# A change to a kernel

A Trainium2 kernel in Tile for eight cores. Each change is traced through the code before it is run; then its result is given, and at the end why.

## The inputs

From the reference program:

~~~python
D_MODEL = 1024
BATCH = 1
SEQ = 512
DEPTH = 2
GRID_W = 64
CTX_LEN = 256
N_MIXERS = 2
EXPAND = 2
E_HY = EXPAND * D_MODEL
FILTER_EMB = 33
FILTER_WIDTH = 64
DECAY_TARGET = 1e-2
FAST_DECAY_PCT = 0.3
SLOW_DECAY_PCT = 1.5
MAX_DECAY = math.log(DECAY_TARGET) / FAST_DECAY_PCT
MIN_DECAY = math.log(DECAY_TARGET) / SLOW_DECAY_PCT
HEAD_DIM = 128
N_HEADS = (EXPAND * D_MODEL) // HEAD_DIM
N_KV = N_HEADS // 4
GROUP = N_HEADS // N_KV
QD = N_HEADS * HEAD_DIM
KVD = N_KV * HEAD_DIM
ROPE_AXIS_DIM = HEAD_DIM // 2
ROPE_THETA = 10000.0
Q_BLOCK = 128
EPS = 1e-6
kernel_name = "hybrid_hyena_gqa_prefix_dit"
_drawn_inputs = setup_float32
def setup_float32(seed: int = 0) -> dict:
    key = jax.random.key(0)
    ks = jax.random.split(key, 32)
    f32 = jnp.float32
    na = (DEPTH + 1) // 2
    nb = DEPTH // 2
    def nrm(k, shape, scale):
        return jax.random.normal(k, shape, f32) * scale
    return {
        "x": nrm(ks[0], (BATCH, SEQ, D_MODEL), 1.0),
        "c": nrm(ks[1], (BATCH, D_MODEL), 1.0),
        "ctx": nrm(ks[2], (BATCH, CTX_LEN, D_MODEL), 1.0),
        "c_ctx": nrm(ks[3], (D_MODEL,), 1.0),
        "norm_g": 1.0 + nrm(ks[4], (DEPTH, D_MODEL), 0.05),
        "ada_w": nrm(ks[5], (DEPTH, D_MODEL, 3 * D_MODEL), D_MODEL ** -0.5),
        "ada_b": nrm(ks[6], (DEPTH, 3 * D_MODEL), 0.02),
        "hy_w_in": nrm(ks[7], (na, D_MODEL, 4 * E_HY), D_MODEL ** -0.5),
        "hy_conv_w": nrm(ks[8], (na, 3, 3 * E_HY), 3 ** -0.5),
        "hy_conv_b": nrm(ks[9], (na, 3 * E_HY), 0.02),
        "hy_fw1": nrm(ks[10], (na, FILTER_EMB, FILTER_WIDTH), FILTER_EMB ** -0.5),
        "hy_fb1": nrm(ks[11], (na, FILTER_WIDTH), 0.02),
        "hy_fw2": nrm(ks[12], (na, FILTER_WIDTH, FILTER_WIDTH), FILTER_WIDTH ** -0.5),
        "hy_fb2": nrm(ks[13], (na, FILTER_WIDTH), 0.02),
        "hy_fw3": nrm(ks[14], (na, FILTER_WIDTH, FILTER_WIDTH), FILTER_WIDTH ** -0.5),
        "hy_fb3": nrm(ks[15], (na, FILTER_WIDTH), 0.02),
        "hy_fw4": nrm(ks[16], (na, FILTER_WIDTH, 2 * E_HY), FILTER_WIDTH ** -0.5),
        "hy_freq": 1.0 + nrm(ks[17], (na, FILTER_WIDTH), 0.05),
        "hy_d": nrm(ks[18], (na, E_HY), 0.5),
        "hy_w_out": nrm(ks[19], (na, E_HY, D_MODEL), E_HY ** -0.5),
        "at_w_in": nrm(ks[20], (nb, D_MODEL, 2 * QD + 2 * KVD), D_MODEL ** -0.5),
        "at_q_g": 1.0 + nrm(ks[21], (nb, HEAD_DIM), 0.05),
        "at_k_g": 1.0 + nrm(ks[22], (nb, HEAD_DIM), 0.05),
        "at_w_out": nrm(ks[23], (nb, QD, D_MODEL), QD ** -0.5),
    }
def setup_float32(seed=0):
    import zlib
    import numpy as np
    out = dict(_drawn_inputs(seed))
    spreads = {}
    factors = {'ctx': 3.006,
     'hy_conv_b': 4.311,
     'hy_fb1': 8.0,
     'hy_fb2': 8.0,
     'hy_fb3': 8.0,
     'hy_freq': 8.0,
     'at_q_g': 8.0,
     'at_k_g': 8.0}
    for name, (base, spread) in spreads.items():
        noise = np.random.default_rng([zlib.crc32(name.encode()), seed]).standard_normal(out[name].shape)
        drawn = base * np.exp(spread * noise) if base else spread * noise
        out[name] = __import__('jax').numpy.asarray(drawn.astype(out[name].dtype))
    for name, factor in factors.items():
        out[name] = (out[name] * factor).astype(out[name].dtype)
    return out
def setup_inputs():
    return {k: jnp.asarray(v).astype(jnp.bfloat16) for k, v in setup_float32(0).items()}
~~~

## The kernel

This version passes the check below. Parts that the changes do not touch are left out, as marked.

~~~python
import math
import numpy as np
import ml_dtypes
import concourse.bass as bass
from concourse import mybir
F32 = mybir.dt.float32
BF16 = mybir.dt.bfloat16
FP16 = mybir.dt.float16
ALU = mybir.AluOpType
AF = mybir.ActivationFunctionType
AX = mybir.AxisListType
GROUPS = [list(range(8))]
EPS = 1e-6
LENS = {"l": 512, "c": 256}
OWN = {"l": 64, "c": 32}
MAGIC = 12582912.0
TWO_PI = 6.283185
def input_shard_spec():
    a8 = ("core_a", "core_b", "hbm")
    return {
        "x": (None, a8, None),
        "ctx": (None, a8, None),
        "c": (None, a8),
        "c_ctx": (a8,),
        "ada_w": (None, a8, None),
    }
def _time_order(L):
    return np.concatenate([np.arange(0, L, 2), np.arange(1, L, 2)])
def _freq_order(L):
    lo = np.arange(L // 2)
    return np.concatenate([lo, L - 1 - lo])
def _consts():
# ... lines 33 to 37 left out
    for L in (512, 256):
# ... lines 39 to 45 left out
        mm = np.arange(L // 2) + 0.5
# ... lines 47 to 50 left out
        tl = np.linspace(0.0, 1.0, L, dtype=np.float32).astype(f8)
        dec.append(np.exp(-tl[t][:, None] * deltas[None]).reshape(L // 128, 128, 2048).transpose(1, 0, 2))
        ang = 2.0 * np.pi * np.arange(L) / L
        fr = np.linspace(1e-4, 15, 16, dtype=np.float32).astype(f8)
        z = np.concatenate([tl[:, None], np.cos(np.outer(ang, fr)), -np.sin(np.outer(ang, fr))], 1)
        zt.append(z[t].T)
    f16 = np.float16
    for i, L in ((0, 512), (2, 256)):
# ... lines 59 to 68 left out
    col = np.tile(np.arange(64), 8)
# ... lines 70 to 76 left out
def kernel(tc, ins, outs):
    nc = tc.nc
    K = _consts()
# ... lines 80 to 82 left out
    SYNC = mybir.DependencyInfo(mybir.DependencyClass.Sync, mybir.DependencyReason.DATA)
    from contextlib import ExitStack
    with ExitStack() as st:
# ... lines 86 to 92 left out
        def S(shape, dt, name):
            return sb.tile(shape, dt, name=name)
        def T(shape, dt, name):
            return cur_pool[0].tile(shape, dt, name=name)
        cnt = [0]
        def uniq(p):
            cnt[0] += 1
            return "%s%d" % (p, cnt[0])
        def W(shape, dt, tag, bufs=2):
            return cur_pool[0].tile(shape, dt, name=uniq(tag), tag=tag, bufs=bufs)
        def V16(tag, bufs=1):
            return W([128, 1024], FP16, tag, bufs)
        def V3(tag, a, b, bufs=1):
            return V16(tag, bufs)[:, 0:a * b].rearrange("p (a b) -> p a b", a=a)
        def PMM():
            return pp[0].tile([128, 512], F32, name=uniq("mm"), tag="mm", bufs=nmm[0])
        def PBIG():
            return pp[0].tile([128, 2, 512], F32, name=uniq("big"), tag="big", bufs=2)
        def PTP(dt=FP16):
            return pp[0].tile([128, 1024], dt, name=uniq("tp"), tag="tp", bufs=2)
        ET = mybir.EngineType
        st.enter_context(tc.manual_schedule(engines={ET.PE, ET.DVE, ET.Activation, ET.Pool, ET.SP}))
        def gather(every, mine, pattern, kw):
            with tc.collective(replica_groups=GROUPS, shared_outs=[every], sems=1) as cc:
                (recv,) = cc.sems
                inc = cc.remote_dma_broadcast_einops(every, mine, remote_sem=recv, **{kw: pattern})
                cc.wait_inc(recv, inc, acquire=[every])
        bq = []
        depth = [3]
        def bulk(out, in_, after=None):
            i = nc.sync.dma_start(out=out, in_=in_)
            d = depth[0]
            if len(bq) >= d:
                tc.add_manual_dep(i.ins, bq[-d].ins.name, SYNC, reason="pace loads")
            if after is not None:
                tc.add_manual_dep(i.ins, after.ins.name, SYNC, reason="pace loads")
            bq.append(i)
            return i
        warm = S([128, 4], F32, "warm")
        nc.vector.memset(warm[:], 0.0)
        xt = S([96, 1024], BF16, "xt")
        crow = T([2, 128], BF16, "crow")
# ... lines 135 to 144 left out
        NG, NB = 0, 16
        win = {}
        def load_win(seg, after=None):
            t = T([128, 8, 256], BF16, "win%d" % seg)
            bulk(t[:], ins["hy_w_in"][0, :, bass.ds(pid * 256 + seg * 2048, 256)].rearrange("(k p) n -> p k n", p=128), after)
            win[seg] = t
        nc.sync.dma_start(out=xt[0:64, :], in_=ins["x"][0, :, :])
        nc.scalar.dma_start(out=xt[64:96, :], in_=ins["ctx"][0, :, :])
# ... lines 153 to 155 left out
        nc.sync.dma_start(out=z2, in_=dram["z2"][:, :])
        nc.scalar.activation(out=warm[:, 0:2], in_=warm[:, 2:4], func=AF.Silu)
        nc.scalar.dma_start(out=crow[0:1, :], in_=ins["c"][:, :])
        nc.scalar.dma_start(out=crow[1:2, :], in_=ins["c_ctx"][:].unsqueeze(0))
# ... lines 160 to 168 left out
        NW, NV, ND = 0, 18, 24
# ... lines 170 to 189 left out
        def keep_warm(n):
            ps = PMM()
            for _ in range(n):
                nc.tensor.matmul(ps[:, 0:256], lhsT=zeros[:, 0:128], rhs=zeros[:], start=True, stop=True)
        def rsqrt(out, ss, n, p, w, name):
            v = S([128, w], F32, "v" + name)
            nc.vector.tensor_scalar(out=v[0:p, :], in0=ss, scalar1=1.0 / n, scalar2=EPS, op0=ALU.mult, op1=ALU.add)
            nc.gpsimd.tensor_tensor(out=out, in0=v[0:p, :], in1=mhalf[0:p, 0:w], op=ALU.pow)
        junk = S([128, 128], BF16, "junk")
        junk0 = W([128, 1536], FP16, "am", 1)[:, 0:1024]
        ss0 = S([96, 1], F32, "ss0")
        nc.scalar.activation(out=junk0[0:96, :], in_=xt[:], func=AF.Square, accum_out=ss0[:])
        nc.scalar.dma_start(out=fw1[:], in_=ins["hy_fw1"][0:1, :, :].to_broadcast([2, 33, 64]))
        nc.scalar.dma_start(out=rowsA[0:16, :], in_=ins["norm_g"][:, :].rearrange("i (k p) -> (i k) p", p=128))
# ... lines 204 to 206 left out
        dg0 = T([96, 96], FP16, "dg0")
        nc.vector.tensor_scalar(out=dg0[:], in0=id16[0:96, 0:96], scalar1=r0[:], scalar2=None, op0=ALU.mult)
        sc = S([128, 2], FP16, "sc")
        tp = PTP(BF16)
        nc.tensor.transpose(tp[:, 0:2], crow[:], idb[0:2, 0:2])
        nc.scalar.activation(out=sc[:], in_=tp[:, 0:2], func=AF.Silu)
        own = {}
        HO = {"l": (0, 64), "c": (64, 96)}
        pso = [PMM() for _ in range(3)]
        for k in range(8):
            nc.tensor.matmul(pso[k // 4][:, 64 * (k % 4):64 * (k % 4) + 64], lhsT=xt[0:64, 128 * k:128 * k + 128], rhs=dg0[0:64, 0:64], start=True, stop=True)
# ... lines 218 to 227 left out
        def hsl(s, k):
            if s == "l":
                return xl[k // 4][:, :, (k % 4) * 64:(k % 4) * 64 + 64]
            return xc[:, :, k * 32:k * 32 + 32]
# ... lines 232 to 234 left out
        def ada_mm(i):
            ps = PMM()
            for m in range(24):
                nc.tensor.matmul(ps[:, 2 * m:2 * m + 2], lhsT=adaw[i][:, 128 * m:128 * m + 128], rhs=sc[:], start=True, stop=True)
            return nc.scalar.copy(part[i][:], ps[:, 0:48])
        gb = [S([128, 8], F32, "adagb%d" % i) for i in range(2)]
        def ada_pre(i):
            nc.vector.scalar_tensor_tensor(out=gb[i][:], in0=colsA[:, NB + 24 * i + 8:NB + 24 * i + 16], scalar=1.0, in1=colsA[:, NG + 8 * i:NG + 8 * i + 8], op0=ALU.add, op1=ALU.mult)
        def ada_fin(i):
            ev = evs[i][:].rearrange("p r f -> p f r")
            md = S([128, 24, 2], F32, "adam%d" % i)
            mf = md[:].rearrange("p m v -> p (m v)")
            g = S([128, 8, 2], F32, "adag%d" % i)
            nc.vector.tensor_reduce(out=mf[:, 0:32], in_=ev[:, 0:32, :], axis=AX.X, op=ALU.add)
            nc.vector.tensor_tensor(out=g[:], in0=md[:, 8:16, :], in1=colsA[:, NG + 8 * i:NG + 8 * i + 8].unsqueeze(2).to_broadcast([128, 8, 2]), op=ALU.mult)
            nc.vector.tensor_tensor(out=md[:, 0:8, :], in0=md[:, 0:8, :], in1=colsA[:, NB + 24 * i:NB + 24 * i + 8].unsqueeze(2).to_broadcast([128, 8, 2]), op=ALU.add)
            nc.vector.tensor_tensor(out=g[:], in0=g[:], in1=gb[i][:].unsqueeze(2).to_broadcast([128, 8, 2]), op=ALU.add)
            return g, md
        def ada_gate(i, md):
            ev = evs[i][:].rearrange("p r f -> p f r")
            mf = md[:].rearrange("p m v -> p (m v)")
            nc.vector.tensor_reduce(out=mf[:, 32:48], in_=ev[:, 32:48, :], axis=AX.X, op=ALU.add)
            nc.vector.tensor_tensor(out=md[:, 16:24, :], in0=md[:, 16:24, :], in1=colsA[:, NB + 24 * i + 16:NB + 24 * i + 24].unsqueeze(2).to_broadcast([128, 8, 2]), op=ALU.add)
        part0 = ada_mm(0)
        with tc.collective(replica_groups=GROUPS, shared_outs=[evs[0][:], xl[0][:], xl[1][:], xc[:]], sems=4) as cc:
            ag = [(evs[0][:], part[0][:]), (xl[0][:], own["l"][0]), (xl[1][:], own["l"][1]), (xc[:], own["c"])]
            incs = [cc.remote_dma_broadcast_einops(o, i, remote_sem=s, repeat="R p f -> S p R f") for (o, i), s in zip(ag, cc.sems)]
            for (o, i), s, inc in zip(ag, cc.sems, incs):
                cc.wait_inc(s, inc, acquire=[o])
        def xt_turn():
            tp = PTP(BF16)
            for k in range(8):
                nc.tensor.transpose(tp[:, 96 * k:96 * k + 96], xt[:, 128 * k:128 * k + 128], idb[0:96, 0:96])
            return tp
# ... lines 269 to 272 left out
        for hf in range(2):
            nc.vector.tensor_scalar(out=bd1[:, 64 * hf:64 * hf + 64], in0=fw1[:], scalar1=z2[:, 384 + hf:385 + hf], scalar2=None, op0=ALU.mult)
        frq = T([128, 4], F32, "frq")
        nc.vector.tensor_scalar(out=frq[:, 0:1], in0=colsF[:, 0:1], scalar1=1.0 / (2.0 * math.pi), scalar2=None, op0=ALU.mult)
        nc.vector.tensor_tensor(out=frq[:, 1:4], in0=frq[:, 0:1].to_broadcast([128, 3]), in1=colsF[:, 1:4], op=ALU.mult)
        def fill_a():
            nc.vector.tensor_copy(out=colsA[:], in_=tpA[:, 0:64])
        fills = {0: (fill_a, lambda: ada_pre(0))}
        def sin_layer(ps, i, out):
            fa, fb = fills.get(i, (lambda: None, lambda: None))
            r = W([128, 384], F32, "sr", 1)
            m = W([128, 384], F32, "sm", 1)
            nc.vector.tensor_scalar(out=r[:], in0=ps, scalar1=frq[:, 0:1], scalar2=frq[:, i + 1:i + 2], op0=ALU.mult, op1=ALU.add)
            fa()
            nc.vector.tensor_scalar(out=m[:], in0=r[:], scalar1=MAGIC, scalar2=MAGIC, op0=ALU.add, op1=ALU.subtract)
            fb()
            nc.vector.tensor_tensor(out=r[:], in0=r[:], in1=m[:], op=ALU.subtract)
            nc.scalar.activation(out=m[:] if out is None else out, in_=r[:], func=AF.Sin, scale=TWO_PI)
            return m
        def mlp_mm(i, cur):
            ps = PMM()
            nc.tensor.matmul(ps[:, 0:384], lhsT=bd1[:] if i == 0 else bd23[:, i - 1, :], rhs=z2[:, 0:384] if i == 0 else cur[:], start=True, stop=True)
            return ps
        def mlp_act(i, ps):
            if i < 2:
                return sin_layer(ps[:, 0:384], i, None)
            sin_layer(ps[:, 0:384], i, h3[:])
            nc.vector.tensor_copy(out=hz[0:64, 0:1], in_=h3[0:64, 0:1])
            nc.vector.tensor_copy(out=hz[64:128, 0:1], in_=h3[64:128, 128:129])
        ps_l0 = mlp_mm(0, None)
        for hf in range(2):
            nc.vector.tensor_copy(out=bd23[64 * hf:64 * hf + 64, :, 64 * hf:64 * hf + 64], in_=fw23[64 * hf:64 * hf + 64, :, :])
# ... lines 305 to 321 left out
        VEC = {"l": 0, "c": 1}
# ... lines 323 to 335 left out
        for q in range(2):
            bulk(adaw[1][:, 1536 * q:1536 * q + 1536], ins["ada_w"][1, :, 1536 * q:1536 * q + 1536])
        wout = [S([128, 16, 1024], BF16, "wout0"), None]
        def load_wout(i, name, after=None):
            v = ins[name][0, :, :].rearrange("(r h p) d -> p h r d", p=128, h=2)
            w = wout[i][:].rearrange("p (r h) d -> p h r d", h=2)
            for h in range(2):
                for q in range(4):
                    bulk(w[:, h, 2 * q:2 * q + 2, :], v[:, h, 2 * q:2 * q + 2, :], after)
# ... lines 345 to 348 left out
        def load_qkv(after):
            depth[0] = 2
            bulk(wqkv[:, :, 0:256], aw[:, :, bass.ds(pid * 256, 256)], after)
            bulk(wqkv[:, :, 256:384], aw[:, :, bass.ds(kvp * 128 + 2048, 128)])
            bulk(wqkv[:, :, 384:512], aw[:, :, bass.ds(kvp * 128 + 2560, 128)])
            bulk(wz[:], aw[:, :, bass.ds(pid * 256 + 3072, 256)])
        def modulate(s):
            v_ = VEC[s]
            for k in range(8):
                sc1, sc2 = gsc0[:, k, v_:v_ + 1], md0[:, k, v_:v_ + 1]
                if s == "c":
                    nc.gpsimd.tensor_scalar(out=hsl(s, k), in0=hsl(s, k), scalar1=sc1, scalar2=sc2, op0=ALU.mult, op1=ALU.add)
                elif k not in (2, 6):
                    nc.vector.tensor_scalar(out=hsl(s, k), in0=hsl(s, k), scalar1=sc1, scalar2=sc2, op0=ALU.mult, op1=ALU.add)
                else:
                    nc.scalar.activation(out=hsl(s, k), in_=hsl(s, k), func=AF.Identity, scale=sc1, bias=sc2)
        SD = W([128, 3072], FP16, "sd", 1)[:].rearrange("p (t a b) -> p t a b", t=6, a=2)
        AM = W([128, 1536], FP16, "am", 1)[:].rearrange("p (t b) -> p t b", t=6)
        def filter_taps(tiles):
            out = []
            for t in tiles:
# ... lines 370 to 373 left out
                ps = pp[0].tile([128, 512], F32, name=uniq("tf"), tag="tp", bufs=2)
# ... lines 375 to 378 left out
            return out
        def filter_decay(tp_):
            for t, ps in tp_:
                nc.vector.tensor_tensor(out=SD[:, t, :, :], in0=ps[:].rearrange("p (a b) -> p a b", a=2),
                                        in1=dect[:, t, :].unsqueeze(1).to_broadcast([128, 2, 256]), op=ALU.mult)
        def filter_abs(tiles):
            for t in tiles:
                ab = W([128, 2, 256], FP16, "ab")
                nc.scalar.activation(out=ab[:], in_=SD[:, t, :, :], func=AF.Abs)
                nc.vector.tensor_tensor(out=AM[:, t, :], in0=ab[:, 0, :], in1=ab[:, 1, :], op=ALU.max)
        FOFF = {"l": 0, "c": 2048}
        NOFF = {"l": 2560, "c": 3584}
        SPEC = {}
        UD = {}
        def spectrum(s, fls=None):
            L = LENS[s]
            nk, nl = L // 128, L // 256
            t0 = 0 if s == "l" else 4
            if s not in SPEC:
                SPEC[s] = [T([128, nl, 2, 256], BF16, "Kr" + s), T([128, nl, 2, 256], BF16, "Ki" + s)]
            hk = nk // 2
            for fl in (range(nl) if fls is None else fls):
                for cs in range(2):
                    ps = PMM()
                    base = FOFF[s] + cs * nk * (L // 2)
                    nbase = NOFF[s] + cs * hk * (L // 2)
                    for hi in range(2):
                        for kt in range(nk):
                            if hi == 1 and (kt >= hk) == (cs == 0):
                                c0 = nbase + (kt % hk) * (L // 2) + fl * 128
                            else:
                                c0 = base + kt * (L // 2) + fl * 128
                            nc.tensor.matmul(ps[:, 256 * hi:256 * hi + 256], lhsT=filt[:, c0:c0 + 128], rhs=SD[:, t0 + kt, cs, :],
                                             start=(kt == 0), stop=(kt == nk - 1))
                    nc.scalar.copy(SPEC[s][cs][:, fl, :, :].rearrange("p a b -> p (a b)"), ps[:])
        def l1norm(s):
            L = LENS[s]
            nk = L // 128
            t0 = 0 if s == "l" else 4
            ps = PMM()
            for h in range(2):
                for kk in range(nk):
                    nc.tensor.matmul(ps[:, h:h + 1], lhsT=AM[:, t0 + kk, 128 * h:128 * h + 128], rhs=ones16[:, 0:1],
                                     start=(kk == 0), stop=(kk == nk - 1))
            il = T([128, 4], F32, "il" + s)
            nc.vector.tensor_scalar(out=il[:, 2:4], in0=ps[:, 0:2], scalar1=float(L) / 64.0, scalar2=None, op0=ALU.mult)
            nc.vector.reciprocal(il[:, 0:2], il[:, 2:4])
            dl = T([128, 2], F32, "dl" + s)
            nc.vector.scalar_tensor_tensor(out=dl[:], in0=il[:, 2:4], scalar=0.5, in1=colsB[:, ND:ND + 2], op0=ALU.mult, op1=ALU.mult)
            dd = T([128, 2, 128], FP16, "dd" + s)
            for h in range(2):
                nc.vector.tensor_scalar(out=dd[:, h, :], in0=id16, scalar1=dl[:, h:h + 1], scalar2=None, op0=ALU.mult)
            UD[s] = dd
            SPEC[s].append(il)
        def proj(s, seg, h):
            L = LENS[s]
            ps = PMM()
            for k in range(8):
                nc.tensor.matmul(ps[:, 0:L], lhsT=win[seg][:, k, 128 * h:128 * h + 128], rhs=hsl(s, k), start=(k == 0), stop=(k == 7))
            return ps
        def half(tag, L, bufs):
            return W([128, 512], FP16, tag, bufs)[:, 0:L]
        def conv_c(s, seg, ps2):
            L = LENS[s]
            o = [half("cv", L, 4) for _ in range(2)]
            for h in range(2):
                b = colsB[:, NV + 2 * seg + h:NV + 2 * seg + h + 1]
                nc.scalar.activation(out=o[h], in_=ps2[h][:, 0:L], func=AF.Identity, bias=b, scale=colsB[:, NW + 6 + 2 * seg + h:NW + 6 + 2 * seg + h + 1])
            return o
        def conv_s(s, seg, ps2, o):
            L = LENS[s]
            wc = [[colsB[:, NW + 6 * j + 2 * seg + h:NW + 6 * j + 2 * seg + h + 1] for j in range(3)] for h in range(2)]
            for h in range(2):
                nc.vector.scalar_tensor_tensor(out=o[h][:, 1:L], in0=ps2[h][:, 0:L - 1], scalar=wc[h][0], in1=o[h][:, 1:L], op0=ALU.mult, op1=ALU.add)
            for h in range(2):
                nc.vector.scalar_tensor_tensor(out=o[h][:, 0:L - 1], in0=ps2[h][:, 1:L], scalar=wc[h][2], in1=o[h][:, 0:L - 1], op0=ALU.mult, op1=ALU.add)
            return o
        def conv(s, seg, ps2):
            return conv_s(s, seg, ps2, conv_c(s, seg, ps2))
        HY = {}
        def make_u(s, x1, vv):
            L = LENS[s]
            H = L // 2
            u = [half("u", L, 2) for h in range(2)]
            eo = [half("eo", L, 2).rearrange("p (e t) -> p e t", e=2) for h in range(2)]
            for h in range(2):
                nc.vector.tensor_tensor(out=u[h], in0=x1[h], in1=vv[h], op=ALU.mult)
            for h in range(2):
                rev = u[h][:, 0:H][:, ::-1]
                nc.vector.tensor_tensor(out=eo[h][:, 0, :], in0=u[h][:, H:L], in1=rev, op=ALU.add)
                nc.vector.tensor_tensor(out=eo[h][:, 1, :], in0=u[h][:, H:L], in1=rev, op=ALU.subtract)
            HY[s] = [eo, eo]
        def turn_u(s):
            L = LENS[s]
            nm = L // 256
            eo = HY[s][1]
            eoT_ = V16("eoT")
            eoT = eoT_[:, 0:nm * 512].rearrange("p (e m c) -> p e m c", e=2, m=nm)
            tp = PTP()
            for h in range(2):
                for e in range(2):
                    for m in range(nm):
                        j = ((e * nm + m) * 2 + h) * 128
                        nc.tensor.transpose(tp[:, j:j + 128], eo[h][:, e, 128 * m:128 * m + 128], id16)
            nc.scalar.copy(eoT_[:, 0:nm * 512], tp[:, 0:nm * 512])
            HY[s][1] = eoT
        def gate_z(s, zb):
            L = LENS[s]
            sz = [half("sz", L, 2) for h in range(2)]
            for h in range(2):
                nc.scalar.activation(out=sz[h], in_=zb[h][:, 0:L], func=AF.Silu)
            return sz
        def gate_c(s, seg, ps2):
            L = LENS[s]
            o = [half("cx", L, 2) for _ in range(2)]
            for h in range(2):
                wc = [colsB[:, NW + 6 * j + 2 * seg + h:NW + 6 * j + 2 * seg + h + 1] for j in range(3)]
                b = colsB[:, NV + 2 * seg + h:NV + 2 * seg + h + 1]
                nc.scalar.activation(out=o[h], in_=ps2[h][:, 0:L], func=AF.Identity, bias=b, scale=wc[1])
                if h == 1 and s == "l":
                    continue
                ta = half("ta", L, 2)
                tb = half("ta", L, 2)
                nc.scalar.activation(out=ta[:, 1:L], in_=ps2[h][:, 0:L - 1], func=AF.Copy, scale=wc[0])
                nc.scalar.activation(out=tb[:, 0:L - 1], in_=ps2[h][:, 1:L], func=AF.Copy, scale=wc[2])
                nc.gpsimd.tensor_tensor(out=o[h][:, 1:L], in0=o[h][:, 1:L], in1=ta[:, 1:L], op=ALU.add)
                nc.gpsimd.tensor_tensor(out=o[h][:, 0:L - 1], in0=o[h][:, 0:L - 1], in1=tb[:, 0:L - 1], op=ALU.add)
            return o
        def gate_s(s, seg, ps2, o):
            L = LENS[s]
            wc = [colsB[:, NW + 6 * j + 2 * seg + 1:NW + 6 * j + 2 * seg + 2] for j in range(3)]
            nc.vector.scalar_tensor_tensor(out=o[1][:, 1:L], in0=ps2[1][:, 0:L - 1], scalar=wc[0], in1=o[1][:, 1:L], op0=ALU.mult, op1=ALU.add)
            nc.vector.scalar_tensor_tensor(out=o[1][:, 0:L - 1], in0=ps2[1][:, 1:L], scalar=wc[2], in1=o[1][:, 0:L - 1], op0=ALU.mult, op1=ALU.add)
        def gate(s, x0, sz):
            L = LENS[s]
            x0g = [half("x0g", L, 2) for h in range(2)]
            for h in range(2):
                nc.vector.tensor_tensor(out=x0g[h], in0=x0[h], in1=sz[h], op=ALU.mult)
            HY[s].append(x0g)
        def fft_fwd(s):
            L = LENS[s]
            nf, nm = L // 128, L // 256
            eoT = HY[s][1]
            Kr, Ki = SPEC[s][:2]
            fo = FOFF[s]
            Y = T([128, nf, 2, 256], BF16, "Y" + s)
            def fin_y(f, m1, m2):
                nc.vector.tensor_tensor(out=Y[:, f, 0, :], in0=m1[:, 0, :], in1=m2[:, 0, :], op=ALU.subtract)
                nc.vector.tensor_tensor(out=Y[:, f, 1, :], in0=m1[:, 1, :], in1=m2[:, 1, :], op=ALU.add)
            for f in range(nf):
                ps = PMM()
                for e in range(2):
                    for m in range(nm):
                        c0 = fo + e * nm * L + m * L + f * 128
                        nc.tensor.matmul(ps[:, 256 * e:256 * e + 256], lhsT=fwd[:, c0:c0 + 128], rhs=eoT[:, e, m, :], start=(m == 0), stop=(m == nm - 1))
                U = W([128, 2, 256], BF16, "U")
                nc.scalar.copy(U[:].rearrange("p a b -> p (a b)"), ps[:])
                m1 = W([128, 2, 256], BF16, "m1")
                m2 = W([128, 2, 256], BF16, "m2")
                nc.vector.tensor_tensor(out=m1[:], in0=U[:], in1=Kr[:, f % (nf // 2), f // (nf // 2), :].unsqueeze(1).to_broadcast([128, 2, 256]), op=ALU.mult)
                nc.vector.tensor_tensor(out=m2[:], in0=U[:, ::-1, :], in1=Ki[:, f % (nf // 2), f // (nf // 2), :].unsqueeze(1).to_broadcast([128, 2, 256]), op=ALU.mult)
                if f:
                    fin_y(f - 1, *mm_)
                mm_ = (m1, m2)
            fin_y(nf - 1, *mm_)
            HY[s].append(Y)
        def fft_out(s):
            L = LENS[s]
            HY[s].append([S([128, L], FP16, "g_%d%s" % (h, s)) for h in range(2)])
        def fft_inv(s, h):
            L = LENS[s]
            H = L // 2
            nf = L // 128
            eo, _, Y, x0g, g = HY[s]
            il = SPEC[s][2]
            fo = FOFF[s]
            ps = PMM()
            for e in range(2):
                for f in range(nf):
                    c0 = fo + e * nf * H + f * H
                    nc.tensor.matmul(ps[:, e * H:e * H + H], lhsT=Y[:, f, e, 128 * h:128 * h + 128], rhs=inv[:, c0:c0 + H], start=(e == 0 and f == 0), stop=False)
            nc.tensor.matmul(ps[:, 0:L], lhsT=UD[s][:, h, :], rhs=eo[h].rearrange("p e t -> p (e t)"), start=False, stop=True)
            ys = W([128, 512], FP16, "ys")
            nc.scalar.activation(out=ys[:, 0:L], in_=ps[:, 0:L], func=AF.Identity, scale=il[:, h:h + 1])
            yy = W([128, 512], FP16, "yy")
            nc.vector.tensor_tensor(out=yy[:, H:L], in0=ys[:, 0:H], in1=ys[:, H:L], op=ALU.add)
            nc.vector.tensor_tensor(out=yy[:, 0:H][:, ::-1], in0=ys[:, 0:H], in1=ys[:, H:L], op=ALU.subtract)
            HY[s + "_last"] = nc.vector.tensor_tensor(out=g[h][:], in0=yy[:, 0:L], in1=x0g[h], op=ALU.mult)
            return g
        def a2a_half(g, s, name):
            ev = S([128, 8, OWN[s]], FP16, name)
            gather(ev[:], g, "R p (S t) -> S p R t", "rearrange")
            return ev
        def out_half(ps, gA, w, s, h, ks=(0, 8)):
            n = OWN[s]
            for k in range(*ks):
                for r in range(8):
                    nc.tensor.matmul(ps[k // 4][:, (k % 4) * n:(k % 4) * n + n], lhsT=w[:, 2 * r + h, 128 * k:128 * k + 128], rhs=gA[:, r, :],
                                     start=(h == 0 and k % 4 == 0 and r == 0), stop=(h == 1 and k % 4 == 3 and r == 7))
        def res_tile(n):
            return sb.tile([128, 8, 64], FP16, name=uniq("res"), tag="res", bufs=2)[:, :, 0:n]
        def residual(ps, md, s, base, out):
            n = OWN[s]
            v_ = VEC[s]
            y = res_tile(n)
            for q in range(2):
                nc.vector.tensor_tensor(out=y[:, 4 * q:4 * q + 4, :], in0=ps[q][:, 0:4 * n].rearrange("p (k t) -> p k t", k=4), in1=md[:, 16 + 4 * q:20 + 4 * q, v_:v_ + 1].to_broadcast([128, 4, n]), op=ALU.mult)
            for q in range(2):
                nc.vector.tensor_tensor(out=out[:, 4 * q:4 * q + 4, :], in0=y[:, 4 * q:4 * q + 4, :], in1=base[:, 4 * q:4 * q + 4, :], op=ALU.add)
        X1 = {}
        def layer1_x(s, ps):
            n = OWN[s]
            o, e = HO[s]
            x1 = S([128, 8, n], FP16, "x1" + s)
            residual(ps, md0, s, xT[:, :, o:e], x1[:])
            sq = S([128, 8, n], BF16, "sq" + s)
            for q in range(2):
                nc.scalar.activation(out=sq[:, 4 * q:4 * q + 4, :], in_=x1[:, 4 * q:4 * q + 4, :], func=AF.Square)
            X1[s] = [x1, sq]
        def layer1_rms(s):
            n = OWN[s]
            v_ = VEC[s]
            x1, sq = X1[s]
            p2 = PMM()
            for k in range(8):
                nc.tensor.matmul(p2[0:n, 0:1], lhsT=sq[:, k, :], rhs=ones16[:, 0:1], start=(k == 0), stop=(k == 7))
            r = S([64, 1], F32, "r1" + s)
            rsqrt(r[0:n, :], p2[0:n, 0:1], 1024, n, 1, "n1" + s)
            return r, p2
        def layer1_xg(s):
            n = OWN[s]
            v_ = VEC[s]
            x1, sq = X1[s]
            xg = res_tile(n)
            nc.vector.tensor_tensor(out=xg, in0=x1[:], in1=gsc1[:, :, v_:v_ + 1].to_broadcast([128, 8, n]), op=ALU.mult)
            return xg
        def layer1_norm(s, r, p2, xg):
            n = OWN[s]
            v_ = VEC[s]
            dg = S([64, 64], FP16, "dg" + s)
            nc.vector.tensor_scalar(out=dg[0:n, 0:n], in0=id16[0:n, 0:n], scalar1=r[0:n, :], scalar2=None, op0=ALU.mult)
            p3 = p2[:, 64:128]
            nc.tensor.matmul(p3[:, 0:n], lhsT=ones16[0:n, :], rhs=dg[0:n, 0:n], start=True, stop=True)
            ho = [S([128, 4, n], FP16, "ho%d%s" % (q, s)) for q in range(2)]
            for q in range(2):
                nc.vector.tensor_tensor(out=ho[q][:], in0=xg[:, 4 * q:4 * q + 4, :], in1=p3[:, 0:n].unsqueeze(1).to_broadcast([128, 4, n]), op=ALU.mult)
            for q in range(2):
                X1[s + "_last"] = nc.vector.tensor_tensor(out=ho[q][:], in0=ho[q][:], in1=sh1[:, 4 * q:4 * q + 4, v_:v_ + 1].to_broadcast([128, 4, n]), op=ALU.add)
            ev = [S([128, 4, 8 * n], FP16, "h1%d%s" % (q, s)) for q in range(2)]
            with tc.collective(replica_groups=GROUPS, shared_outs=[ev[0][:], ev[1][:]], sems=2) as cc:
                inc = [cc.remote_dma_broadcast_einops(ev[q][:], ho[q][:], remote_sem=cc.sems[q], repeat="R p k t -> S p k (R t)") for q in range(2)]
                for q in range(2):
                    cc.wait_inc(cc.sems[q], inc[q], acquire=[ev[q][:]])
            return ev
        def proj2(s, seg):
            return [proj(s, seg, h) for h in range(2)]
        modulate("l")
        b1 = [PMM(), PMM()]
        for kh in range(2):
            for h in range(2):
                for k in range(4 * kh, 4 * kh + 4):
                    nc.tensor.matmul(b1[h][:], lhsT=win[1][:, k, 128 * h:128 * h + 128], rhs=hsl("l", k), start=(k == 0), stop=(k == 7))
        cur = mlp_act(1, ps_l1)
        nc.scalar.activation(out=w4c[:, 0, :], in_=w4[:, 1, :], func=AF.Copy, scale=-1.0)
        nc.scalar.copy(w4c[:, 1, :], w4[:, 1, :])
        modulate("c")
        tp = PTP(BF16)
        nc.tensor.transpose(tp[:, 0:26], rowsB[:], idb[0:26, 0:26])
        colsB = T([128, 26], F32, "colsB")
        nc.vector.tensor_copy(out=colsB[:], in_=tp[:, 0:26])
        ps_l2 = mlp_mm(2, cur)
        b2 = proj2("l", 2)
        x1_ = conv_c("l", 1, b1)
        mlp_act(2, ps_l2)
        conv_s("l", 1, b1, x1_)
        vv_ = conv_c("l", 2, b2)
        tf = filter_taps(range(2))
        filter_decay(tf)
        b0 = [proj("l", 0, 0)]
        conv_s("l", 2, b2, vv_)
        filter_abs(range(2))
        tf = filter_taps(range(2, 4))
        filter_decay(tf)
        b0.append(proj("l", 0, 1))
        x0_ = gate_c("l", 0, b0)
        make_u("l", x1_, vv_)
        spectrum("l", [0])
        turn_u("l")
        gate_s("l", 0, b0, x0_)
        filter_abs(range(2, 4))
        spectrum("l", [1])
        fft_fwd("l")
        b3 = proj2("l", 3)
        l1norm("l")
        sz = gate_z("l", b3)
        gate("l", x0_, sz)
        ada_gate(0, md0)
        ada_mm(1)
        gains = S([128, 2, 2, 128], FP16, "gains")
        sc_ = 128.0 ** -0.5
        nc.scalar.activation(out=gains[:, 0, 0, :], in_=gq[:, 0, :], func=AF.Copy, scale=sc_)
        nc.scalar.copy(gains[:, 0, 1, :], gq[:, 1, :])
        for hv in range(2):
            nc.scalar.copy(gains[:, 1, :, :].rearrange("p g (a b c) -> p g a b c", a=2, b=2)[:, :, :, hv, :],
                           gains[:, 0, :, :].rearrange("p g (a b c) -> p g a b c", a=2, b=2)[:, :, :, 1 - hv, :])
        gather(evs[1][:], part[1][:], "R p f -> S p R f", "repeat")
        fft_out("l")
        fft_inv("l", 0)
        gl = fft_inv("l", 1)
        load_qkv(HY["l_last"])
        gAl = [S([128, 8, 64], FP16, "gA%dl" % h) for h in range(2)]
        with tc.collective(replica_groups=GROUPS, shared_outs=[gAl[0][:], gAl[1][:]], sems=2) as cc:
            inc = [cc.remote_dma_broadcast_einops(gAl[h][:], gl[h][:], remote_sem=cc.sems[h], rearrange="R p (S t) -> S p R t") for h in range(2)]
            for h in range(2):
                cc.wait_inc(cc.sems[h], inc[h], acquire=[gAl[h][:]])
        tabs = S([128, 2, 4, 3, 128], FP16, "tabs")
        rope = rope_[:].rearrange("p (a t d) -> p a t d", a=2, t=4)
        for a in range(2):
            for hh in range(3):
                gi = 0 if hh < 2 else 1
                nc.gpsimd.tensor_tensor(out=tabs[:, a, :, hh, :], in0=rope[:, a, :, :],
                                        in1=gains[:, a, gi, :].unsqueeze(1).to_broadcast([128, 4, 128]), op=ALU.mult)
        bc1 = proj2("c", 1)
        cx1 = conv("c", 1, bc1)
        bc2 = proj2("c", 2)
        cvv = conv_c("c", 2, bc2)
        tf = filter_taps(range(4, 6))
        ada_pre(1)
        gsc1, md1 = ada_fin(1)
        ada_gate(1, md1)
        sh1 = S([128, 8, 2], FP16, "sh1")
        nc.vector.tensor_copy(out=sh1[:], in_=md1[:, 0:8, :])
        conv_s("c", 2, bc2, cvv)
        make_u("c", cx1, cvv)
        ps = [PMM(), PMM()]
        out_half(ps, gAl[0], wout[0], "l", 0)
        out_half(ps, gAl[1], wout[0], "l", 1)
        layer1_x("l", ps)
        bc0 = [proj("c", 0, 0)]
        rl = layer1_rms("l")
        xgl = layer1_xg("l")
        bc0.append(proj("c", 0, 1))
        h1l = layer1_norm("l", *rl, xgl)
        filter_decay(tf)
        filter_abs(range(4, 6))
        turn_u("c")
        spectrum("c")
        fft_fwd("c")
        bc3 = proj2("c", 3)
        cx0 = gate_c("c", 0, bc0)
        csz = gate_z("c", bc3)
        l1norm("c")
        gate("c", cx0, csz)
        fft_out("c")
        for h in range(2):
            gc = fft_inv("c", h)
        gAc = [S([128, 8, 32], FP16, "gA%dc" % h) for h in range(2)]
        with tc.collective(replica_groups=GROUPS, shared_outs=[gAc[0][:], gAc[1][:]], sems=2) as cc:
            inc = [cc.remote_dma_broadcast_einops(gAc[h][:], gc[h][:], remote_sem=cc.sems[h], rearrange="R p (S t) -> S p R t") for h in range(2)]
            for h in range(2):
                cc.wait_inc(cc.sems[h], inc[h], acquire=[gAc[h][:]])
        est.close()
        pst.close()
        pp[0] = st.enter_context(tc.psum_pool(name="psB", bufs=1, reuse_waits="tile"))
        nmm[0] = 2
        cur_pool[0] = st.enter_context(tc.sbuf_pool(name="late", bufs=1, reuse_waits="tile"))
        wout[1] = T([128, 16, 1024], BF16, "wout1")
        qT = T([128, 2, 512], FP16, "qT")
        kT = T([128, 768], FP16, "kT")
        V = T([128, 6, 128], FP16, "V")
        rq = T([128, 6, 4], F32, "rq")
        ssq = T([128, 6, 4], F32, "ssq")
        vsq = T([128, 6, 4], F32, "vsq")
        def head_rsqrt(t, a, b):
            nc.vector.tensor_scalar(out=vsq[:, t, a:b], in0=ssq[:, t, a:b], scalar1=1.0 / 128, scalar2=EPS, op0=ALU.mult, op1=ALU.add)
            nc.gpsimd.tensor_tensor(out=rq[:, t, a:b], in0=vsq[:, t, a:b], in1=mhalf[:, a:b], op=ALU.pow)
        def qkv_mm(tt, ps=None, ks=(0, 8)):
            if ps is None:
                ps = PMM() if tt % 2 == 0 else PBIG()[:, 0, :]
            for k in range(*ks):
                nc.tensor.matmul(ps[:], lhsT=h1l[k // 4][:, k % 4, 128 * tt:128 * tt + 128], rhs=wqkv[:, k, :], start=(k == 0), stop=(k == 7))
            return ps
        def qkv_ev(tt, ps):
            for hh in range(3):
                nc.scalar.activation(out=junk[:, 0:128], in_=ps[:, 128 * hh:128 * hh + 128], func=AF.Square, accum_out=ssq[:, tt, hh:hh + 1])
            p16 = W([128, 3, 128], FP16, "p16")
            nc.scalar.copy(p16[:].rearrange("p a b -> p (a b)"), ps[:, 0:384])
            nc.scalar.copy(V[:, tt, :], ps[:, 384:512])
            return p16
        def qkv_rope(tt, p16):
            head_rsqrt(tt, 0, 3)
            t1 = W([128, 3, 128], FP16, "t1")
            t2 = W([128, 3, 128], FP16, "t2")
            nc.vector.tensor_tensor(out=t1[:], in0=p16[:], in1=tabs[:, 0, tt, :, :], op=ALU.mult)
            v5 = lambda ap: ap.rearrange("p h (a b c) -> p (h a) b c", a=2, b=2)
            for half in range(2):
                nc.vector.tensor_tensor(out=v5(t2[:])[:, :, half, :], in0=v5(p16[:])[:, :, 1 - half, :], in1=v5(tabs[:, 1, tt, :, :])[:, :, half, :], op=ALU.mult)
            nc.vector.tensor_tensor(out=t1[:], in0=t1[:], in1=t2[:], op=ALU.add)
            kk = W([128, 128], FP16, "kk")
            nc.vector.tensor_scalar(out=kk[:], in0=t1[:, 2, :], scalar1=rq[:, tt, 2:3], scalar2=None, op0=ALU.mult)
            return t1, kk
        def qkv_turn(tt, t1, kk):
            tp = PTP()
            for hh in range(2):
                nc.tensor.transpose(tp[:, 128 * hh:128 * hh + 128], t1[:, hh, :], id16)
            nc.tensor.transpose(tp[:, 256:384], kk[:], id16)
            nc.scalar.copy(qT[:, :, 128 * tt:128 * tt + 128], tp[:, 0:256].rearrange("p (a b) -> p a b", a=2))
            nc.vector.tensor_copy(out=kT[:, 128 * tt:128 * tt + 128], in_=tp[:, 256:384])
        gz = T([128, 2, 512], FP16, "gz")
        def z_gate(h):
            ps = PMM()
            for k in range(8):
                nc.tensor.matmul(ps[:], lhsT=wz[:, k, 128 * h:128 * h + 128], rhs=h1l[k // 4][:, k % 4, :], start=(k == 0), stop=(k == 7))
            th = W([128, 512], FP16, "th")
            nc.scalar.activation(out=th[:], in_=ps[:], func=AF.Tanh, scale=0.5)
            nc.vector.scalar_tensor_tensor(out=gz[:, h, :], in0=th[:], scalar=1.0, in1=ps[:], op0=ALU.add, op1=ALU.mult)
        def ctx_mm(cc):
            ps = PMM()
            for k in range(8):
                nc.tensor.matmul(ps[:, 0:256], lhsT=h1c[k // 4][:, k % 4, 128 * cc:128 * cc + 128], rhs=wqkv[:, k, 256:512], start=(k == 0), stop=(k == 7))
            nc.scalar.activation(out=junk[:, 0:128], in_=ps[:, 0:128], func=AF.Square, accum_out=ssq[:, 4 + cc, 2:3])
            return ps
        def ctx_turn(ps2):
            v2 = lambda t: t[:, 4:6, 2]
            nc.vector.tensor_scalar(out=v2(vsq), in0=v2(ssq), scalar1=1.0 / 128, scalar2=EPS, op0=ALU.mult, op1=ALU.add)
            nc.gpsimd.tensor_tensor(out=v2(rq), in0=v2(vsq), in1=mhalf[:, 0:2], op=ALU.pow)
            for cc in range(2):
                nc.scalar.copy(V[:, 4 + cc, :], ps2[cc][:, 128:256])
            kc = [W([128, 128], FP16, "kc") for _ in range(2)]
            tp = PTP()
            for cc in range(2):
                nc.vector.scalar_tensor_tensor(out=kc[cc][:], in0=ps2[cc][:, 0:128], scalar=rq[:, 4 + cc, 2:3], in1=gains[:, 0, 1, :], op0=ALU.mult, op1=ALU.mult)
                nc.tensor.transpose(tp[:, 128 * cc:128 * cc + 128], kc[cc][:], id16)
            nc.scalar.copy(kT[:, 512:768], tp[:, 0:256])
        p0 = qkv_ev(0, qkv_mm(0))
        p1 = qkv_ev(1, qkv_mm(1))
        qk0 = qkv_rope(0, p0)
        ps = [PBIG()[:, 0, :], PMM()]
        out_half(ps, gAc[0], wout[0], "c", 0)
        out_half(ps, gAc[1], wout[0], "c", 1)
        layer1_x("c", ps)
        qkv_turn(0, *qk0)
        ps2 = qkv_mm(2, None, (0, 6))
        rc = layer1_rms("c")
        xgc = layer1_xg("c")
        qkv_mm(2, ps2, (6, 8))
        ps3 = qkv_mm(3, None, (0, 3))
        h1c = layer1_norm("c", *rc, xgc)
        load_wout(1, "at_w_out", X1["c_last"])
        qkv_mm(3, ps3, (3, 8))
        p2_ = qkv_ev(2, ps2)
        p3_ = qkv_ev(3, ps3)
        qk1 = qkv_rope(1, p1)
        z_gate(0)
        qkv_turn(1, *qk1)
        qk2 = qkv_rope(2, p2_)
        z_gate(1)
        nc.scalar.activation(out=warm[:, 0:2], in_=warm[:, 2:4], func=AF.Exp)
        pc = [ctx_mm(cc) for cc in range(2)]
        qkv_turn(2, *qk2)
        qk3 = qkv_rope(3, p3_)
        ctx_turn(pc)
        qkv_turn(3, *qk3)
        og = [T([128, 512], FP16, "og%d" % h) for h in range(2)]
        fin = T([128, 8, 64], BF16, "fin")
        tiles = [(h, tt) for h in range(2) for tt in range(4)]
        AT = {}
        def at_scores(i):
            h, tt = tiles[i]
            big = PBIG()
            s_ = big[:].rearrange("p a b -> p (a b)")[:, 0:768]
            q_ = qT[:, h, 128 * tt:128 * tt + 128]
            nc.tensor.matmul(s_[:, 0:512], lhsT=q_, rhs=kT[:, 0:512], start=True, stop=True)
            nc.tensor.matmul(s_[:, 512:768], lhsT=q_, rhs=kT[:, 512:768], start=True, stop=True)
            nm_ = W([128, 2], F32, "nm")
            nc.vector.tensor_reduce(out=nm_[:, 0:1], in_=s_, axis=AX.X, op=ALU.max, negate=True)
            AT[i] = (s_, nm_)
        def at_recip(i):
            P, sm = AT[i]
            rs = W([128, 1], F32, "rs_")
            nc.vector.reciprocal(rs[:], sm[:])
            AT[i] = (P, rs)
        def at_exp(i):
            h, tt = tiles[i]
            s_, nm_ = AT[i]
            nc.vector.tensor_tensor(out=nm_[:, 1:2], in0=nm_[:, 0:1], in1=rq[:, tt, h:h + 1], op=ALU.mult)
            P = W([128, 768], FP16, "P", 3)
            sm = W([128, 1], F32, "sm_", 3)
            nc.scalar.activation(out=P[:], in_=s_, func=AF.Exp, bias=nm_[:, 1:2], scale=rq[:, tt, h:h + 1], accum_out=sm[:])
            AT[i] = (P, sm)
        def at_norm(i):
            P, rs = AT[i]
            nc.vector.tensor_scalar(out=P[:], in0=P[:], scalar1=rs[:], scalar2=0.5, op0=ALU.mult, op1=ALU.mult)
        def at_turn(i):
            P, _ = AT[i]
            tp = PTP()
            for j in range(6):
                nc.tensor.transpose(tp[:, 128 * j:128 * j + 128], P[:, 128 * j:128 * j + 128], id16)
            PT = W([128, 768], FP16, "PT")
            nc.scalar.copy(PT[:], tp[:, 0:768])
            AT[i] = PT
        def at_values(i):
            h, tt = tiles[i]
            PT = AT[i]
            po = PMM() if i < 5 else PBIG()[:, 0, :]
            for j in range(6):
                nc.tensor.matmul(po[:, 0:128], lhsT=V[:, j, :], rhs=PT[:, 128 * j:128 * j + 128], start=(j == 0), stop=(j == 5))
            nc.vector.tensor_tensor(out=og[h][:, 128 * tt:128 * tt + 128], in0=po[:, 0:128], in1=gz[:, h, 128 * tt:128 * tt + 128], op=ALU.mult)
        oA = []
        yps = None
        for i in range(11):
            if i < 8:
                at_scores(i)
            if 1 <= i <= 8:
                at_recip(i - 1)
            if 2 <= i <= 9:
                at_turn(i - 2)
            if i < 8:
                at_exp(i)
            if 1 <= i <= 8:
                at_norm(i - 1)
            if i >= 3:
                at_values(i - 3)
            if i == 6:
                oA.append(a2a_half(og[0][:], "l", "oA0"))
            if i >= 8:
                if i == 8:
                    yps = [PMM(), PMM()]
                out_half(yps, oA[0], wout[1], "l", 0, ((0, 3), (3, 6), (6, 8))[i - 8])
        oA.append(a2a_half(og[1][:], "l", "oA1"))
        out_half(yps, oA[1], wout[1], "l", 1)
        residual(yps, md1, "l", X1["l"][0][:], fin[:])
        fo = [T([64, 512], BF16, "fo%d" % q) for q in range(2)]
        foA = [T([64, 8, 512], BF16, "foA%d" % q) for q in range(2)]
        ov = outs[0][0, :, :].rearrange("(r t) (h d) -> h t r d", r=8, h=2)
        for q in range(2):
# ... lines 915 to 917 left out
            nc.scalar.copy(fo[q][:], tp[0:64, 0:512])
        with tc.collective(replica_groups=GROUPS, shared_outs=[foA[0][:], foA[1][:]], sems=2) as cc:
            inc = [cc.remote_dma_broadcast_einops(foA[q][:], fo[q][:], remote_sem=cc.sems[q], repeat="R p f -> S p R f") for q in range(2)]
            for q in range(2):
                cc.wait_inc(cc.sems[q], inc[q], acquire=[foA[q][:]])
        for q in range(2):
            nc.sync.dma_start(out=ov[q], in_=foA[q][:])
~~~

## The check

Each version is built for the chip and then run in the instruction-level simulator with its race detector on. The run must end, and the outputs must be finite and agree with the reference within bounds. A version can fail by a data race, a semaphore race, a deadlock, NaN or inf, wrong values, a read of memory that it has not written, or a refusal by the build. The simulator fills memory that was never written with NaN and refuses most reads of bytes that still belong to an earlier tile. Tile gives a tile its slot at its first write; tiles of one tag take their slots in the order in which the code first writes them, while other ready work may be reordered; a deadlock over slots is found when the kernel is built.

## Change 1, to the kernel above

~~~diff
--- before.py
+++ after.py
@@ -488,10 +488,11 @@
             for h in range(2):
                 nc.scalar.activation(out=sz[h], in_=zb[h][:, 0:L], func=AF.Silu)
             return sz
-        def gate_c(s, seg, ps2):
-            L = LENS[s]
-            o = [half("cx", L, 2) for _ in range(2)]
-            for h in range(2):
+        def gate_c(s, seg, ps2, o=None, hs=(0, 1)):
+            L = LENS[s]
+            if o is None:
+                o = [half("cx", L, 2) for _ in range(2)]
+            for h in hs:
                 wc = [colsB[:, NW + 6 * j + 2 * seg + h:NW + 6 * j + 2 * seg + h + 1] for j in range(3)]
                 b = colsB[:, NV + 2 * seg + h:NV + 2 * seg + h + 1]
                 nc.scalar.activation(out=o[h], in_=ps2[h][:, 0:L], func=AF.Identity, bias=b, scale=wc[1])
@@ -715,19 +716,20 @@
         out_half(ps, gAl[1], wout[0], "l", 1)
         layer1_x("l", ps)
         bc0 = [proj("c", 0, 0)]
+        filter_decay(tf)
         rl = layer1_rms("l")
         xgl = layer1_xg("l")
+        cx0 = gate_c("c", 0, bc0, None, (0,))
+        filter_abs(range(4, 6))
         bc0.append(proj("c", 0, 1))
         h1l = layer1_norm("l", *rl, xgl)
-        filter_decay(tf)
-        filter_abs(range(4, 6))
+        gate_c("c", 0, bc0, cx0, (1,))
         turn_u("c")
         spectrum("c")
+        l1norm("c")
         fft_fwd("c")
         bc3 = proj2("c", 3)
-        cx0 = gate_c("c", 0, bc0)
         csz = gate_z("c", bc3)
-        l1norm("c")
         gate("c", cx0, csz)
         fft_out("c")
         for h in range(2):
@@ -786,7 +788,7 @@
             nc.vector.tensor_copy(out=kT[:, 128 * tt:128 * tt + 128], in_=tp[:, 256:384])
         gz = T([128, 2, 512], FP16, "gz")
         def z_gate(h):
-            ps = PMM()
+            ps = PBIG()[:, 0, :]
             for k in range(8):
                 nc.tensor.matmul(ps[:], lhsT=wz[:, k, 128 * h:128 * h + 128], rhs=h1l[k // 4][:, k % 4, :], start=(k == 0), stop=(k == 7))
             th = W([128, 512], FP16, "th")
@@ -810,35 +812,34 @@
                 nc.vector.scalar_tensor_tensor(out=kc[cc][:], in0=ps2[cc][:, 0:128], scalar=rq[:, 4 + cc, 2:3], in1=gains[:, 0, 1, :], op0=ALU.mult, op1=ALU.mult)
                 nc.tensor.transpose(tp[:, 128 * cc:128 * cc + 128], kc[cc][:], id16)
             nc.scalar.copy(kT[:, 512:768], tp[:, 0:256])
+        nc.scalar.activation(out=warm[:, 0:2], in_=warm[:, 2:4], func=AF.Exp)
         p0 = qkv_ev(0, qkv_mm(0))
         p1 = qkv_ev(1, qkv_mm(1))
         qk0 = qkv_rope(0, p0)
+        qk1 = qkv_rope(1, p1)
         ps = [PBIG()[:, 0, :], PMM()]
         out_half(ps, gAc[0], wout[0], "c", 0)
         out_half(ps, gAc[1], wout[0], "c", 1)
         layer1_x("c", ps)
         qkv_turn(0, *qk0)
-        ps2 = qkv_mm(2, None, (0, 6))
+        ps2 = qkv_mm(2, None, (0, 4))
         rc = layer1_rms("c")
         xgc = layer1_xg("c")
-        qkv_mm(2, ps2, (6, 8))
-        ps3 = qkv_mm(3, None, (0, 3))
+        qkv_mm(2, ps2, (4, 8))
         h1c = layer1_norm("c", *rc, xgc)
         load_wout(1, "at_w_out", X1["c_last"])
-        qkv_mm(3, ps3, (3, 8))
+        ps3 = qkv_mm(3)
         p2_ = qkv_ev(2, ps2)
         p3_ = qkv_ev(3, ps3)
-        qk1 = qkv_rope(1, p1)
-        z_gate(0)
         qkv_turn(1, *qk1)
         qk2 = qkv_rope(2, p2_)
+        z_gate(0)
+        qk3 = qkv_rope(3, p3_)
+        qkv_turn(2, *qk2)
+        pc = [ctx_mm(cc) for cc in range(2)]
         z_gate(1)
-        nc.scalar.activation(out=warm[:, 0:2], in_=warm[:, 2:4], func=AF.Exp)
-        pc = [ctx_mm(cc) for cc in range(2)]
-        qkv_turn(2, *qk2)
-        qk3 = qkv_rope(3, p3_)
+        qkv_turn(3, *qk3)
         ctx_turn(pc)
-        qkv_turn(3, *qk3)
         og = [T([128, 512], FP16, "og%d" % h) for h in range(2)]
         fin = T([128, 8, 64], BF16, "fin")
         tiles = [(h, tt) for h in range(2) for tt in range(4)]
~~~

### Trace

1. The diff, in order.
   - `gate_c` gains `o=None, hs=(0, 1)`. It touches tag `cx` (2 slots), tag `ta` (2 slots), Activation and Pool.
   - In the context Hyena section, `filter_decay(tf)` moves ahead of `layer1_rms("l")`. `gate_c` is split around `proj("c", 0, 1)` and `layer1_norm`. `filter_abs(range(4, 6))` moves up, and `l1norm("c")` moves before `fft_fwd("c")`. These touch tags `mm`, `tp`, `ab`, and tiles `SD`, `AM`.
   - `z_gate` takes its bank from `big` in place of `mm`.
   - In the attention prelude, the Exp warm-up and `qkv_rope(1)` move earlier. `qkv_mm(2)` is split 4/4, and `qkv_mm(3)` becomes one piece after `layer1_norm`. The order becomes `z_gate(0)`, rope 3, turn 2, `ctx_mm`, `z_gate(1)`, turn 3, `ctx_turn`.

2. `gate_c`: are both halves written under the name that `gate` reads?
   - The first call has `o is None`, makes two `cx` tiles, runs h = 0 and returns the list as `cx0`.
   - The second call passes `cx0` with `hs=(1,)`, so `o[1]` is filled in place and its return value is not needed.
   - In the second call `wc` and `b` are built with h = 1. `ps2[1]` is `bc0[1]`, appended before the call. In the first call only `ps2[0]` is indexed, so the one-element list suffices.
   - The call `gate_c("l", 0, b0)` takes the defaults and is unchanged. `gate("c", cx0, csz)` reads both halves after both writes.

3. `cx` and `ta` slots.
   - The earlier `cx` tiles are `x0_`, last read by `gate("l", ...)`, far above. First-write order is o[0], then o[1].
   - Each context h takes two `ta` tiles, so h = 1 needs the Pool adds of h = 0 to finish. Those adds follow the pow of `layer1_rms("l")` on Pool, and that pow waits for DVE's `v`, which waits for PE's rms matmuls and Activation's squares in `layer1_x`.
   - All of these are written earlier than the h = 1 activations. No edge runs back from them, so there is no cycle.

4. Could the engines block each other in that stretch under the manual schedule?
   - PE: `proj(c,0,0)`, rms, `proj(c,0,1)`, p3 matmul. Activation: squares, gate h0, two Abs, gate h1. DVE: residual, decay 4 and 5, `v`, xg, two max, `dg`, ho. Pool: pow, gate h0 adds, gate h1 adds, with any Pool part of the h1l collective between the last two.
   - Abs waits on `SD` from decay. Decay waits on the taps matmuls, issued on PE before `out_half`. The max waits on Abs, and Abs follows gate h0, which needs the first projection and free `cx` and `ta` slots.
   - `dg` waits on pow. p3 then waits on `dg`, which sits behind the max on DVE.
   - Every edge points to something written earlier, so the stretch drains.

5. `mm` and `tp` pressure in the first PSUM pool.
   - The value of `nmm[0]` there is in left-out lines. Old peak in this stretch: `bc0[0]`, p2 and `bc0[1]` together, with both `bc0` banks held through `spectrum`, `fft_fwd` and `bc3`.
   - New: `bc0[0]` can go after gate h0 and `bc0[1]` after gate h1, both before `turn_u`. Lifetimes shrink.
   - `l1norm` adds no tile; it takes its one `mm` earlier.
   - The two taps banks of tag `tp` are released by the earlier decay, before `turn_u("c")` asks for one.

6. `l1norm("c")` before `fft_fwd("c")`: do its inputs and list positions hold?
   - It reads `AM[:, 4:6]`, written by the moved `filter_abs`, and appends `il` to `SPEC["c"]`, created by `spectrum("c")` just before. `il` is therefore index 2, as `fft_inv` reads it, and `fft_fwd` slices `[:2]`.
   - `HY["c"]` becomes eo, eoT, Y (fft_fwd), x0g (gate), g (fft_out), matching the five-name unpack.

7. Decay and abs moved earlier: does anything still read the old `SD` or `AM` columns? Spectrum and norm for "l" use t = 0..3, while this writes t = 4, 5. The ranges are disjoint, and Tile tracks the tile besides. How `filter_taps` fills the bank is partly left out, but its call did not move.

8. PSUM in the late pool: `mm` 2 banks, `big` 2×2, `tp` 2, in all 8 banks of 2 KiB. Walk the allocations.
   - mm: #1 qkv 0, #2 `ps[1]`, #3 qkv 2, #4 p2 of context rms, #5 and #6 `ctx_mm`.
   - big: #1 qkv 1, #2 `ps[0]`, #3 qkv 3, #4 `z_gate(0)`, #5 `z_gate(1)`.
   - mm #3 needs #1, freed by `qkv_ev(0)`. #4 needs #2, freed by `layer1_x("c")`, written before. #5 and #6 take the slots of #3 and #4; #3 is freed by `qkv_ev(2)`. #4 is freed by the ho multiplies in `layer1_norm`.
   - big #3 needs #1 (`qkv_ev(1)`), #4 needs #2 (`layer1_x`), #5 needs #3 (`qkv_ev(3)`).
   - Would `z_gate(1)` stall while `pc` holds both `mm` slots until `ctx_turn`? With `PMM` it would have, but `ps = PBIG()[:, 0, :]` takes `big`. `at_scores(0)` then takes z_gate 0's slot.

9. Legality of the `z_gate` view: `[128, 512]` fp32 is one 2 KiB bank, the Trainium skill's limit for a matmul output. `ps[:]` on such a view is already used in `qkv_mm`. The DVE instruction has one PSUM input, `ps`, beside `th` in SBUF.

10. Open accumulation: `qkv_mm(2)` runs k = 0..3, then rms matmuls with `start` land elsewhere, then k = 4..7 on `ps2`. The Trainium skill says `first_mm` clears bits of the whole bank. p2 is mm #4 while `ps2` is the live mm #3, so the banks differ. k = 0 alone starts and k = 7 alone stops.

11. SBUF rotation, and that of the PSUM tag `tp`, with two slots each.
   - `p16`: #3 needs rope 0 and #4 needs rope 1, both now written before `qkv_ev(2)`.
   - `t1`/`kk`: rope 0 and 1 fill both slots. Rope 2 needs turn 0, rope 3 needs turn 1, and both precede.
   - `tp`: turns 0 to 3, then `ctx_turn`, each emptied by its copies.

12. Moved reads.
   - `ctx_mm` still follows `h1c`. `ctx_turn` follows `pc`, and its `ssq[:, 4:6, 2]` is written by `ctx_mm`.
   - The warm-up reads `warm[:, 2:4]`, memset at the start. The exp set holds tanh by the Trainium skill, and loads are placed wherever needed.
   - Collectives keep their order on every core.

13. Weighing: no arithmetic changes, and every slot wait points backwards. The riskiest new access is `z_gate(1)` while `pc` is held; `ps = PBIG()[:, 0, :]`, with `qkv_ev(3)` already emptying that slot, closes it. The forecast is a pass.

Verdict before the run: it passes the check (chance of passing: 93 in 100).

### Result

The version passed the check.

## Why change 1 passed

A near version deadlocked:

~~~text
concourse.bass_interp.DeadlockException: Deadlock detected!
Tile mm176_1484 (needed by I-1485, InstMatmult from kernel.py::793) is waiting for a slot of tag 'mm' of pool 'psB' (bufs=2); all of that tag's slots are held by mm174_1464, mm175_1474.
If the tiles on a line above must be live at the same time, raise bufs= for their tag or give some of them another tag.
Core 0, ins I-1486, InstMatmult from kernel.py::793 deadlocked waiting for instruction I-1485, InstMatmult from kernel.py::793 to start in instruction I-1486
Core 0, ins I-1487, InstMatmult from kernel.py::793 deadlocked waiting for instruction I-1486, InstMatmult from kernel.py::793 to start in instruction I-1487
[cut]
~~~

From that version to this one:

~~~diff
--- before.py
+++ after.py
@@ -789,5 +789,5 @@
         gz = T([128, 2, 512], FP16, "gz")
         def z_gate(h):
-            ps = PMM()
+            ps = PBIG()[:, 0, :]
             for k in range(8):
                 nc.tensor.matmul(ps[:], lhsT=wz[:, k, 128 * h:128 * h + 128], rhs=h1l[k // 4][:, k % 4, :], start=(k == 0), stop=(k == 7))
~~~

The change puts `z_gate(1)` between `pc = [ctx_mm(cc) for cc in range(2)]` and `ctx_turn(pc)`. Tag `mm` has two slots there (`nmm[0] = 2`), and both context tiles stay live until `ctx_turn` copies V from `ps2[cc][:, 128:256]` on ScalarE and forms `kc` from `ps2[cc][:, 0:128]` on VectorE.

The near version still drew the gate's bank with `ps = PMM()`. Its message has mm176_1484 waiting for tag `mm` of pool `psB`, held by mm174_1464 and mm175_1474. These are the `z_gate(1)` tile and the two `ctx_mm` tiles: line 793 is the matmul of `z_gate`, `uniq` numbers every draw in written order, and only before `z_gate(1)` do two `mm` draws come directly ahead.

The wait closes into a cycle because the code lists these engines in `manual_schedule`, so they follow the written order. The reads that free the slots stand behind `z_gate(1)`'s Tanh on ScalarE and its `gz` product on VectorE, and both need the matmuls that lack a slot.

`ps = PBIG()[:, 0, :]` breaks the cycle. The fifth `big` tile needs the slot of `qkv_mm(3)`, whose reads in `qkv_ev(3)` are written earlier. The rule comes from the message: no slot is free while two live tiles hold both.

On a chip. No chip run of this version is shown, and a pass in the simulator leaves that open.

The trace in hindsight. Step 8 decided it: it walked both tags and asked about `z_gate(1)` while `pc` is held. Its "With `PMM` it would have" is borne out by the near version, where the stall is a deadlock. Its counts hold on recount: six `mm` tiles and five `big` tiles before `at_scores(0)`, with 2, 4 and 2 banks. Step 5 miscounts the old peak: `gate_c` stood after `bc3`, so both `bc0` banks and both `bc3` banks were live together, four `mm` tiles and not three. Its conclusion that lifetimes shrink still holds. 

The passing version's build settles the slot doubts of steps 4 and 5. Step 5 rested on the left-out value of `nmm[0]` in the first pool, and step 7 on the partly left-out `filter_taps`.

To carry over. When a call that draws a PSUM tile is moved between the writing and the reading of other tiles, count the live tiles of its tag at that point. If all slots are held, check whether the reads that free them are queued behind the moved call on their engines.
